# A change to a kernel

A Trainium2 kernel in raw Bass. Each change is traced through the code before it is run; then its result is given, and at the end why.

## The inputs

From the reference program:

~~~python
D_MODEL = 1024
BATCH = 1
SEQ = 1024
DEPTH = 1
GRID_W = 64
HEAD_DIM = 64
RW_HEADS = 4
RW_WIDTH = RW_HEADS * HEAD_DIM
RW_DECAY_RANK = 32
RW_ICLR_RANK = 32
RW_GATE_RANK = 64
RW_GN_EPS = 64e-5
NA_HEADS = 4
NA_WIDTH = NA_HEADS * HEAD_DIM
NA_WIN_ROWS = 8
NA_WIN_COLS = 16
MLA_HEADS = 8
MLA_Q_RANK = 256
MLA_KV_RANK = 128
MLA_NOPE_DIM = 64
MLA_ROPE_DIM = 32
MLA_V_DIM = 64
MLA_WIDTH = MLA_HEADS * MLA_V_DIM
ROPE_THETA = 10000.0
Q_BLOCK = 128
MIX_WIDTH = RW_WIDTH + NA_WIDTH + MLA_WIDTH
RW_IN = 3 * RW_WIDTH + 2 * RW_DECAY_RANK + 2 * RW_ICLR_RANK + RW_GATE_RANK
NA_IN = 3 * NA_WIDTH
MLA_IN = MLA_Q_RANK + MLA_KV_RANK + MLA_ROPE_DIM
IN_WIDTH = RW_IN + NA_IN + MLA_IN
D_FF = -(-8 * D_MODEL // (3 * 256)) * 256
DN_ALPHA = (2 * DEPTH) ** 0.25
DN_BETA = (8 * DEPTH) ** -0.25
LN_EPS = 1e-5
RMS_EPS = 1e-6
NEG_INF = -1e30
kernel_name = "hybrid_rwkv7_natten2d_mla_encoder"
~~~

The reference program's inputs, by name, type and shape:

~~~text
x: float32 [1, 1024, 1024]
ln_in_g: float32 [1024]
ln_in_b: float32 [1024]
w_in: float32 [1, 1024, 2144]
rw_mu: float32 [1, 2, 960]
rw_w0: float32 [1, 2, 256]
rw_w2: float32 [1, 2, 32, 256]
rw_a0: float32 [1, 2, 256]
rw_a2: float32 [1, 2, 32, 256]
rw_g2: float32 [1, 64, 256]
rw_k_k: float32 [1, 256]
rw_k_a: float32 [1, 256]
rw_r_k: float32 [1, 4, 64]
rw_gn_g: float32 [1, 256]
rw_gn_b: float32 [1, 256]
na_rpb: float32 [1, 4, 15, 31]
mla_q_norm_g: float32 [1, 256]
mla_w_q_b: float32 [1, 256, 768]
mla_kv_norm_g: float32 [1, 128]
mla_w_kv_b: float32 [1, 128, 1024]
w_out: float32 [1, 1024, 1024]
ln1_g: float32 [1, 1024]
ln1_b: float32 [1, 1024]
w_ffn_gate: float32 [1, 1024, 2816]
w_ffn_up: float32 [1, 1024, 2816]
w_ffn_down: float32 [1, 2816, 1024]
ln2_g: float32 [1, 1024]
ln2_b: float32 [1, 1024]
~~~

## The kernel

This version passes the check below. Parts that the changes do not touch are left out, as marked.

~~~python
from contextlib import ExitStack
import concourse.bass as bass
from concourse import mybir
F32 = mybir.dt.float32
F32R = mybir.dt.float32r
ALU = mybir.AluOpType
ACT = mybir.ActivationFunctionType
AX = mybir.AxisListType
ds = bass.ds
P = 128
T = 1024
D = 1024
# ... lines 13 to 17 left out
FT = D_FF // P
# ... lines 19 to 26 left out
C_ID, C_HEADS, C_ONES, C_REC_F, C_REC_B, C_BEFORE_F, C_BEFORE_B, C_LV = 0, 1, 2, 3, 4, 5, 6, 7
# ... lines 28 to 41 left out
HF = FT // 2
# ... lines 43 to 96 left out
def bank_plan():
# ... lines 98 to 102 left out
        elif kind in TOGETHER:
            banks[job] = (4 + turn[0], 6 + turn[1])
            turn = [1 - turn[0], 1 - turn[1]]
        elif kind in LEVEL_JOBS:
            banks[job] = (4 + 2 * d + turn[d],)
            turn[d] = 1 - turn[d]
        elif kind in ("A", "KR", "R"):
# ... lines 110 to 115 left out
    last, before = {}, {}
    for job in PLAN:
        before[job] = sorted({last[b] for b in banks[job] if b in last})
        last.update(dict.fromkeys(banks[job], job))
    return banks, before
# ... lines 121 to 135 left out
def hybrid_encoder(nc, a, out):
    with ExitStack() as ctx:
# ... lines 138 to 160 left out
        def cst(c, n=1):
            return consts[:, c * P:(c + n) * P]
        def pcol(name, i=0, rows=slice(0, P)):
# ... lines 164 to 166 left out
        ident = cst(C_ID)
# ... lines 168 to 192 left out
        def window(row):
            first = min(max(row - 4, 0), 8)
            return first, first - row + 7
# ... lines 196 to 209 left out
        inv_own = [[reg(HT0 + 7168 + 256 * b, 256) for b in range(2)],
                   [reg(guard_at + 2 * T + 128 + 256 * b, 256) for b in range(2)]]
        g_max = stats[:, 136:152].rearrange("p (b c) -> p b c", b=2)
        HEADS = 8
# ... lines 214 to 270 left out
        def at_chunk(d, i):
            j = i if d == 0 else NT - 1 - i
            return slice(P * j, P * j + P)
        def keys(tile, d, hp, i, e):
            return tile[64 * e:64 * e + 64, 2 * d + hp, at_chunk(d, i)]
        def quads(d, p):
            even, odd = slice(64 * p, 64 * p + 32), slice(64 * p + 32, 64 * p + 64)
            return (even, odd) if d == 0 else (odd, even)
        def halves_of(d):
            low, high = slice(0, 64), slice(64, 128)
# ... lines 281 to 283 left out
        own_block = cst(C_BLOCK).rearrange("p (k c) -> p k c", c=32).unsqueeze(1).to_broadcast([P, 4, 4, 32])
# ... lines 285 to 357 left out
        psum = ctx.enter_context(nc.psum_tensor("psum", [P, 8, HALF], F32))
        def bank(b, cols=HALF, rows=slice(0, P)):
            return psum[rows, b, 0:cols]
# ... lines 361 to 397 left out
        s_done, e_ready, g_done, g_max_ready, pv_done, inverted, o_ready = (
            sem("s_done"), sem("e_ready"), sem("g_done"), sem("g_max_ready"), sem("pv_done"),
            sem("inverted"), sem("o_ready"))
# ... lines 401 to 444 left out
            eng.wait_ge(left_sums, 3 * f + 3)
        def gate_loaded(eng, f):
            eng.wait_ge(weights_in[f % 2], 16 * (NM // 2 + (f + 1) % 2) + 16 * (f // 2 + 1))
        def up_loaded(eng, f):
            eng.wait_ge(weights_in[2 + f % 2], 16 * HEADS + 16 * (f // 2 + 1))
        def act_kept(eng, step, n):
            f = first_of(step) + n
            if f < BACK:
                eng.wait_ge(rows_in_place[f // 4], 32 + 64)
            else:
                eng.wait_ge(ff_ready, count_at(2, f, 1))
        def right_summed(eng, step):
            phase, f = step
            eng.wait_ge(right_sums, {1: max(2, 3 * f + 1), 2: 3 * HF + f + 1, 3: min(3 * f + 5, 3 * HF)}[phase])
        def one_count(phase, f):
            return 16 * ((phase // 2) * ((HF + 1 - f % 2) // 2) + f // 2 + 1)
        out_sem = sem("out_written")
        block = ctx.enter_context(nc.Block())
        @block.sync
        def _(sp):
            for t in range(NT):
                sp.dma_start(resid[:, t, :], a["x"][t]).then_inc(rows_in_place[t // 2], 16)
                if t == 0:
                    sp.dma_start(ident, a["consts"][:, 0:P]).then_inc(ident_in, 16)
            sp.dma_start(w_raw[0], a["w_in"][0]).then_inc(weights_in[0], 16)
            sp.dma_start(consts[:, P:], a["consts"][:, P:]).then_inc(const_in, 16)
            sp.dma_start(w_raw[1], a["w_in"][1]).then_inc(weights_in[1], 16)
            sp.dma_start(wv_raw, a["w_nv"]).then_inc(wv_in, 16)
            with sp.Fori(0, NM // 2 - 1) as i:
                for s in range(NSLOT):
                    sp.wait_ge(p_lo_ready, i * 2 + (s + 1))
                    sp.dma_start(w_raw[s], a["w_in"][i * 2 + (s + 2)]).then_inc(weights_in[s], 16)
            sp.wait_ge(p_lo_ready, NM - 2)
            sp.dma_start(w_raw[0], a["w_in"][NM - 1]).then_inc(weights_in[0], 16)
            sp.wait_ge(wv_lo_ready, 4)
            sp.dma_start(lora_w, a["lora"][:, 0:8, :]).then_inc(lora_in, 16)
            sp.wait_ge(vproj_done, NT)
            for hp in range(2):
                sp.dma_start(na_bias[hp], a["rpb"][:, hp]).then_inc(bias_in, 16)
            sp.dma_start(rope_sb, a["rope"]).then_inc(rope_in, 16)
            for b in range(2):
                sp.dma_start(w_q[b], a["w_q"][b]).then_inc(weights_in[2 + b], 16)
                sp.dma_start(w_kv[b], a["w_kv"][b]).then_inc(weights_in[2 + b], 16)
            def head_max(i, b):
                sp.wait_ge(mt_copied, 2 * i + (b + 1))
                sp.dma_start(q_raw[b][96:97, :], max_row[0:NT, b, :]).then_inc(max_in[b], 16)
            def head_weights(i, b):
                sp.wait_ge(pr_v, 2 * i + (b + 1))
# ... lines 493 to 499 stand in the diff
                             inv_dram[b:b + 1, :].partition_broadcast(64)).then_inc(scale_in, 16)
            head_max(0, 0)
            head_weights(0, 0)
            sp.wait_ge(na_inv_ready, 2)
            for g in range(4):
                e, q = g // 2, 32 * (g % 2)
                sp.dma_start(na_dram[e].rearrange("(n q) -> n q", q=64)[:, q:q + 32],
                             na_turned[32 * g:32 * g + 32, :]).then_inc(scale_out, 16)
            sp.wait_ge(scale_out, 64)
            for e in range(2):
                sp.dma_start(na_scale[64 * e:64 * e + 64].rearrange("p h t -> p (h t)"),
                             na_dram[e:e + 1, :].partition_broadcast(64)).then_inc(scale_in, 16)
            head_max(0, 1)
            sp.wait_ge(scale_in, 32)
            spread_sums(0, 0)
            head_weights(0, 1)
            with sp.Fori(0, HEADS // 2 - 2) as j:
                head_max(j + 1, 0)
                spread_sums(j, 1)
                head_weights(j + 1, 0)
                head_max(j + 1, 1)
                spread_sums(j + 1, 0)
                head_weights(j + 1, 1)
            head_max(HEADS // 2 - 1, 0)
            spread_sums(HEADS // 2 - 2, 1)
            head_max(HEADS // 2 - 1, 1)
            spread_sums(HEADS // 2 - 1, 0, last=True)
            sp.dma_start(gate_w, a["lora"][:, 8:10, :]).then_inc(lora_in, 16)
            sp.wait_ge(o_ready, HEADS + 1)
            spread_sums(HEADS // 2 - 1, 1, last=True)
            sp.wait_ge(gate_done, 2)
            sp.dma_start(reg(W_OUT_AT[2], 1024), a["w_out"][2]).then_inc(w_out_in[0], 16)
            sp.wait_ge(job_done, max(DONE_AT[j] for j in PLAN if j[3] < NT // 2))
            for k in W_OUT_EARLY:
                sp.dma_start(w_out_half(k, 0), a["w_out"][k, :, 0:HALF]).then_inc(w_out_in[0], 16)
            sp.wait_ge(out_v, len(DVE_JOBS))
            sp.dma_start(reg(W_OUT_AT[7], 1024), a["w_out"][7]).then_inc(w_out_in[1], 16)
            for k in W_OUT_EARLY:
                sp.dma_start(w_out_half(k, 1), a["w_out"][k, :, HALF:1024]).then_inc(w_out_in[2], 16)
            for k in range(2):
                sp.dma_start(reg(W_OUT_AT[k], 1024), a["w_out"][k]).then_inc(w_out_in[3], 16)
            sp.dma_start(reg(X0, 8192), resid_dram).then_inc(resid_in, 16)
            for f in range(2):
                sp.dma_start(raw_gate[f], a["w_gate"][f]).then_inc(weights_in[f], 16)
                sp.dma_start(raw_up[f], a["w_up"][f]).then_inc(weights_in[2 + f], 16)
            sp.wait_ge(gn_ms, 2)
            for b in range(2):
                sp.dma_start(ln1_rows[b], a["rows"][2 + b:3 + b, :].partition_broadcast(P)).then_inc(rows1_in, 16)
# ... lines 548 to 630 left out
        def _(pool):
# ... lines 632 to 639 left out
            for t in range(NT):
                pool.wait_ge(ln_tr, 8 * (t // 4 + 1))
                own.add(pool.tensor_tensor(resid[:, t, :], resid[:, t, :], g_row, ALU.mult))
                own.wait()
                pool.tensor_tensor(resid[:, t, :], resid[:, t, :], b_row, ALU.add).then_inc(resid_ready, 1)
            pool.wait_ge(resid_ready, NT)
            pool.dma_start(resid_dram, reg(X0, 8192)).then_inc(spilled, 16)
            def ones(b):
                pool.memset(k_hi[b][96:97, :].bitcast(F32), 1.0).then_inc(k_ones, 1)
                pool.wait_ge(k_ones, b + 1)
            pool.wait_ge(vproj_done, NT)
            own.add(pool.memset(q_diag[:, :, :], 0.0))
            own.wait()
            ones(0)
            pool.wait_ge(rope_in, 16)
            pool.wait_ge(lat_ready, 3)
            pool.tensor_tensor(k_turned[64:96, :], gate_sh[64:96], rope_sb[64:96, :], ALU.mult).then_inc(kpe_ready, 1)
            pool.tensor_tensor(e_ring[0][64:96, :], gate_sh[96:128], rope_sb[96:128, :], ALU.mult).then_inc(kpe_ready, 1)
            pool.wait_ge(kpe_ready, 2)
            pool.tensor_tensor(k_turned[64:96, :], k_turned[64:96, :], e_ring[0][64:96, :], ALU.add).then_inc(kpe_ready, 1)
            own.wait()
            pool.wait_ge(evac_a, NM + NSLOT)
            pool.wait_ge(evac_v, NM + NSLOT)
            for n in range(NU):
                row, hp = n // 2, n % 2
                if n >= 2:
                    pool.wait_ge(na_s_done, n - 1)
                for e in range(2):
                    rows = slice(64 * e, 64 * e + 64)
                    pool.tensor_copy(q_diag[rows, n % 2, 64 * e:64 * e + 64],
                                     proj[rows, M_NQ + hp, 1 + 64 * row:1 + 64 * row + 64]).then_inc(q_diag_ready, 1)
            pool.wait_ge(q_diag_ready, 2 * NU)
            pool.wait_ge(na_pv, NU)
            ones(1)
            pool.wait_ge(z_sig, 8)
            pool.wait_ge(kk_ready, 2)
            pool.wait_ge(s_done, 1)
            for q in range(4):
                hp = q % 2
                own.add(pool.tensor_tensor(Bt[:, q], Kt[:, q], kk[:, hp], ALU.mult))
                own.wait()
                own.add(pool.tensor_scalar(Bt[:, q], Bt[:, q], -1.0, None, ALU.mult))
                own.add(pool.tensor_scalar(Kt[:, q], Kt[:, q], pcol("k_a", hp), one_less_ka[:, hp:hp + 1],
                                           ALU.mult, ALU.add))
                own.wait()
                own.add(pool.tensor_tensor(Kt[:, q], Kt[:, q], k_sh[:, hp], ALU.mult))
                own.wait()
                pool.wait_ge(ex_ready, 4 * (q + 1))
                own.add(pool.tensor_tensor(Bt[:, q], Bt[:, q], half, ALU.mult))
# ... lines 689 to 695 stand in the diff
                    computed(pool, ("G", d, m - 2, i))
                elif i:
                    computed(pool, ("G", d, m + 2, i - 1))
                pool.tensor_tensor(Lev[d][m % 2], Araw[i % 2][d], four_heads(cst((C_LV if d == 0 else C_LVT) + m - 1)),
                                   ALU.mult).then_inc(lev_ready, 1)
            def turned_full(d, m, i):
                if m == 1:
                    pool.wait_ge(inv0_ready, 2 * i + d + 1)
                    if i:
                        computed(pool, ("D6", 0, 0, i - 1))
                else:
                    pool.wait_ge(xt_ready, XTC_AT[d, m - 1, i])
                pool.tensor_tensor(Xt[d].rearrange("p h (k c) -> p h k c", c=32), spread(Xtcs[i % 2][d]), own_block,
                                   ALU.mult).then_inc(xt_full, 1)
            def own_blocks(full, compact, which, i):
                for d in range(2):
                    pool.wait_ge(xt_ready, XTC_AT[d, 4, i])
                    rows64 = halves_of(d)[which]
                    for at in (rows64.start, rows64.start + 32):
                        rows = slice(at, at + 32)
                        pool.tensor_copy(full[d][rows, :, rows], compact[d][rows]).then_inc(xt_full, 1)
            for i in range(NT):
                if i:
                    pool.wait_ge(xt_full, OTHER_HALF_AT[i - 1])
                for m in range(1, 5):
                    for d in range(2):
                        level(d, m, i)
                    for d in range(2):
                        turned_full(d, m, i)
                pool.wait_ge(xt_full, XT_AT[1, 4, i])
                own_blocks(X, Xcs[i % 2], 1, i)
                own_blocks(Xt, Xtcs[i % 2], 0, i)
                own_blocks(X, Xcs[i % 2], 0, i)
            pool.wait_ge(rows1_in, 32)
            for t in range(NT):
                pool.wait_ge(ln_tr, 2 * KT + 8 * (t // 4 + 1))
                if t >= 4:
                    pool.wait_ge(ff_done, FF_AT[t - 2, 1])
                own.add(pool.tensor_tensor(resid[:, t, :], resid[:, t, :], ln1_rows[0], ALU.mult))
                own.wait()
                pool.tensor_tensor(resid[:, t, :], resid[:, t, :], ln1_rows[1], ALU.add).then_inc(resid_ready, 1)
        @block.scalar
        def _(act):
            def sd_in(hf):
                act.wait_ge(var_ready, hf + 1)
                act.activation(sd[:, 4 * hf:4 * hf + 4], mv[:, 4 * hf:4 * hf + 4, 1], ACT.Sqrt).then_inc(sd_ready, 1)
            def p_hi(j):
                act.wait_ge(weights_in[j % 2], 16 * (j // 2) + 16)
                act.activation(w_parts[j % 2][0], w_raw[j % 2], ACT.Copy).then_inc(p_hi_ready, 1)
# ... lines 745 to 765 left out
            act.sem_inc(evac_a, NSLOT)
# ... lines 767 to 878 left out
            def head_exps(i, b, ahead, ahead2, with_decays=False, last=False):
                for kt in range(NT):
                    if with_decays and kt in (2, 6):
                        decays(2 * b + kt // 4)
                    act.wait_ge(s_done, 16 * i + (8 * b + kt + 1))
                    if kt >= NE:
                        act.wait_ge(pv_done, 8 * i + (4 * b + (kt - NE) // 2 + 1))
                    at = 2 * (1 - kt % 2)
                    act.activation(halves(e_ring[kt % NE]), psum[:, at:at + 2, :], ACT.Exp, scale=MLA_SCALE).then_inc(e_ready, 1)
# ... lines 888 to 893 left out
                row = HEADS // 2 - 1 if last else i
# ... lines 895 to 900 left out
            act.sem_inc(o_ready, 1)
# ... lines 902 to 906 left out
            with act.Fori(0, HEADS // 2 - 2) as j:
                for b in range(2):
                    head_exps(j + 1, b, True, True)
            for b in range(2):
                head_exps(HEADS // 2 - 1, b, b == 0, False, last=True)
# ... lines 912 to 1088 left out
            for f in range(2, FT):
                last = f == FT - 1
                copy_part(f, 0)
                if not last:
# ... lines 1093 to 1095 left out
                if last:
# ... lines 1097 to 1102 left out
                if last:
# ... lines 1104 to 1108 left out
                if not last:
# ... lines 1110 to 1119 left out
        def _(v):
            own = Chain(v, dve)
            def normalise_in(hf):
# ... lines 1123 to 1132 left out
                own.add(v.reciprocal(rs[:, 4 * hf:4 * hf + 4], sd[:, 4 * hf:4 * hf + 4]))
# ... lines 1134 to 1155 left out
            v.sem_inc(evac_v, NSLOT)
# ... lines 1157 to 1164 left out
            def inverse_norm(hp):
# ... lines 1166 to 1168 left out
                own.add(v.reciprocal(key_norm[hp], key_norm[hp]))
# ... lines 1170 to 1201 left out
            def unit_latents(j):
                v.wait_ge(ms_sd, j + 1)
                own.add(v.reciprocal(lat_sq[j], lat_sq[j]))
# ... lines 1205 to 1217 left out
            for n, (first, each) in enumerate(((0, 4), (4, 3))):
                v.tensor_copy(v_sh[n][0:64], v_na[64:128, first:first + each, :]).then_inc(shifted, 1)
                v.tensor_copy(v_sh[n][64:128], v_na[0:64, first + 1:first + 1 + each, :]).then_inc(shifted, 1)
            v.wait_ge(bias_in, 32)
            keep = cst(C_COLS)[:, 0:64].unsqueeze(1).to_broadcast([P, NDR, 64])
            fill = cst(C_COLS)[:, 64:128].unsqueeze(1).to_broadcast([P, NDR, 64])
# ... lines 1224 to 1241 left out
            def queries_lo(i, b, bank0=0):
                v.wait_ge(q_nope, 2 * i + (b + 1))
                v.tensor_tensor(halves(q_lo[b][0:64, :]), psum[0:64, bank0:bank0 + 2, :], halves(q_hi[b][0:64, :]),
                                ALU.subtract).then_inc(q_split, 1)
            def keys_lo(i, b, at=5):
                v.wait_ge(k_nope, 2 * i + (b + 1))
                for hf in range(NH):
                    cols = slice(HALF * hf, HALF * hf + HALF)
                    ins = v.tensor_tensor(k_lo[b][0:64, cols], psum[64 * hf:64 * hf + 64, at, :], k_hi[b][0:64, cols], ALU.subtract)
                ins.then_inc(k_split, 1)
            def turned_queries_lo(i, b):
                v.wait_ge(q_rounded, 2 * i + (b + 1))
                v.tensor_tensor(q_lo[b][64:96, :], q_raw[b][64:96, :], q_hi[b][64:96, :], ALU.subtract).then_inc(q_split, 1)
            def turned_keys_hi(b):
                v.wait_ge(kpe_ready, 2 * b + 3)
                v.tensor_copy(k_hi[b][64:96, :], k_turned[64:96, :]).then_inc(kpe_ready, 1)
            def turned_keys_lo(b):
                v.wait_ge(kpe_ready, 2 * b + 4)
                v.tensor_tensor(k_lo[b][64:96, :], k_turned[64:96, :], k_hi[b][64:96, :], ALU.subtract).then_inc(kpe_ready, 1)
            def row_max(i, b, t, bank0=4):
                v.wait_ge(g_done, 16 * i + (8 * b + t + 1))
                v.tensor_reduce(g_max[:, b, t:t + 1], psum[:, bank0:bank0 + 2, :], AX.XY, ALU.max,
                                negate=True).then_inc(g_max_ready, 1)
            for n in range(NU):
                row, hp, b = n // 2, n % 2, n % 2
                dr = window(row)[1]
                v.wait_ge(na_s_done, n + 1)
                if n >= 2:
                    v.wait_ge(na_e_ready, n - 1)
                v.scalar_tensor_tensor(out=na_s[:, b], in0=bank(b), scalar=0.125,
                                       in1=na_bias[hp][:, dr:dr + 8, :].rearrange("p r c -> p (r c)"),
                                       op0=ALU.mult, op1=ALU.add).then_inc(na_s_biased, 1)
                v.wait_ge(na_s_biased, n + 1)
                v.tensor_reduce(na_max[:, b:b + 1], na_s[:, b], AX.X, ALU.max,
                                negate=True).then_inc(na_max_ready, 1)
                if n == 0:
                    turned_keys_hi(0)
                elif n == 1:
                    turned_keys_lo(0)
                elif Q_UNIT < n <= Q_UNIT + 3:
                    turn_queries(0, 0, n - Q_UNIT - 1, 6)
                elif n == Q_UNIT + 4:
                    queries_lo(0, 0, 6)
                elif n == Q_UNIT + 5:
                    turned_queries_lo(0, 0)
                elif n == K_UNIT + 2:
                    keys_lo(0, 0, 6)
                elif n - 1 in G_UNITS:
                    row_max(0, 0, G_UNITS.index(n - 1), 6)
# ... lines 1291 to 1304 stand in the diff
                    own.add(v.tensor_tensor_scan(x[:, c], cst(C_ONES), x[:, c], 0.0, ALU.mult, ALU.add))
                own.wait()
                own.add(v.tensor_scalar(middle[:, q], x[:, :, P - 1], -0.5, None, ALU.mult))
                own.wait()
                v.tensor_tensor(x, x, middle[:, q].unsqueeze(2).to_broadcast([P, NT, P]), ALU.add).then_inc(sums_ready, 1)
            def head_steps(i, b, ahead, beside):
                nxt = (i + (b + 1) // 2, (b + 1) % 2)
                for kt in range(NT):
                    if ahead and kt:
                        row_max(*nxt, kt - 1)
                    if ahead and kt == NT - 1:
                        row_max(*nxt, kt)
# ... lines 1317 to 1323 stand in the diff
                out = mix[:, ds(4 + i, 1), :].rearrange("p o c -> p (o c)")
                v.tensor_tensor(out, out, inv_row[last], ALU.mult)
            def scale_na(hp):
# ... lines 1327 to 1345 stand in the diff
            v.transpose(na_turned, na_sum).then_inc(na_inv_ready, 1)
            pair(0, None)
            with v.Fori(0, HEADS // 2 - 2) as j:
# ... lines 1349 to 1360 stand in the diff
            for q in range(4):
                hp = q % 2
                if q < 2:
                    v.tensor_tensor(by_chunk(At[:, q])[:, :, 0], by_chunk(kk[:, hp])[:, :, 0], lead[:, q],
                                    ALU.mult).then_inc(prods_ready, 1)
                    v.tensor_tensor(by_chunk(At[:, q])[:, :, 1:P], by_chunk(Rt[:, q])[:, :, 0:P - 1],
                                    by_chunk(kk[:, hp])[:, :, 1:P], ALU.mult).then_inc(prods_ready, 1)
                else:
                    v.tensor_tensor(At[:, q], Rt[:, q], kk[:, hp], ALU.mult).then_inc(prods_ready, 1)
                v.wait_ge(prods_ready, PRODS[q] - 1)
                v.tensor_tensor(Rt[:, q], Rt[:, q], r_sh[:, hp], ALU.mult).then_inc(prods_ready, 1)
                if q < 2:
                    v.wait_ge(prods_ready, PRODS[q])
                    v.scalar_tensor_tensor(out=bonus[:, hp], in0=Kt[:, q], scalar=pcol("r_k", hp), in1=Rt[:, q],
                                           op0=ALU.mult, op1=ALU.mult).then_inc(rk_ready, 1)
            for hp in range(2):
                v.wait_ge(bonus_done, hp + 1)
                v.tensor_tensor(halves(bonus[:, hp]), psum[:, 4 + 2 * hp:6 + 2 * hp, :], halves(v_sh2[:, hp]),
                                ALU.mult).then_inc(bonus_ready, 1)
            own.add(v.memset(sfac, 1.0))
            own.wait()
            own.add(v.tensor_tensor(sfac[:, 0:2, 0:NT - 1], gfac[:, 0:2, 0:NT - 1], gfac[:, 0:2, 1:NT], ALU.mult))
            for j in range(NT - 1):
                own.add(v.tensor_tensor(sfac[:, 2:4, j:j + 1], gfac[:, 2:4, NT - 1 - j:NT - j],
                                        gfac[:, 2:4, NT - 2 - j:NT - 1 - j], ALU.mult))
            own.wait()
            for ap in (y_out, *Zs, *X):
                v.memset(ap, 0.0).then_inc(y_cleared, 1)
            v.wait_ge(y_cleared, 5)
            for job in PLAN:
                kind, d, m, i = job
                if job in DVE_AT:
                    computed(v, job)
                b0 = BANKS[job][0]
                Xc, Xtc = Xcs[i % 2], Xtcs[i % 2]
                if kind == "A":
                    heads_of = two_banks(b0)
                    if i >= 2:
                        v.wait_ge(xt_full, OTHER_HALF_AT[i - 2])
                    v.wait_ge(out_a, ACT_AT[job])
                    for p in range(4):
                        rows = slice(32 * p, 32 * p + 32)
                        level0 = cst(C_OWN)[rows, 32 * d:32 * d + 32].unsqueeze(1).unsqueeze(1).to_broadcast([32, 2, 2, 32])
                        ins = v.tensor_tensor(Xtc[d][rows].rearrange("p (q e) c -> p e q c", e=2),
                                              heads_of[rows, :, 0:2, 32 * p:32 * p + 32], level0, ALU.mult)
                        if p < 3:
                            own.add(ins)
                    ins.then_inc(out_v, 1)
                    v.wait_ge(out_v, DVE_AT[job])
                    unit = cst(C_OWN)[:, 64:96].unsqueeze(1).to_broadcast([P, 4, 32])
# ... lines 1411 to 1433 left out
                elif kind == "KR":
                    heads_of = psum[:, b0:b0 + 2, :].rearrange("p e (q w t) -> p e q w t", q=2, w=2)
                    for w, dst, mask in ((0, KRm, (C_REC_F, C_REC_B)[d]), (1, KAm, (C_BEFORE_F, C_BEFORE_B)[d])):
                        ins = v.tensor_tensor(dst[d].rearrange("p (q e) t -> p e q t", e=2), heads_of[:, :, :, w, :],
                                              cst(mask).unsqueeze(1).unsqueeze(1).to_broadcast([P, 2, 2, P]), ALU.mult)
                    ins.then_inc(out_v, 1)
                elif kind == "R":
                    mask = (C_REC_F, C_REC_B)[d]
                    v.tensor_tensor(Rm[d].rearrange("p (q e) t -> p e q t", e=2), two_banks(b0)[:, :, 0:2, :],
                                    cst(mask).unsqueeze(1).unsqueeze(1).to_broadcast([P, 2, 2, P]),
                                    ALU.mult).then_inc(out_v, 1)
                    if d == 1 and i == 1:
                        scale_pair(HEADS // 2 - 1, last=True)
                elif kind == "S":
                    for e in range(2):
                        rows = slice(64 * e, 64 * e + 64)
# ... lines 1450 to 1466 left out
            for hp in range(2):
                v.wait_ge(gn_sd, hp + 1)
                own.add(v.reciprocal(Bt[:, hp], Bt[:, hp]))
# ... lines 1470 to 1483 left out
            def normalise1(hf):
                v.wait_ge(sd_ready, NH + hf + 1)
                own.add(v.reciprocal(rs[:, 4 * hf:4 * hf + 4], sd[:, 4 * hf:4 * hf + 4]))
# ... lines 1487 to 1496 left out
            def turned_lo(hf, n):
# ... lines 1498 to 1500 left out
                cols = slice(HALF * (k % 2), HALF * (k % 2) + HALF)
# ... lines 1502 to 1707 left out
            def add_product(phase, w, t):
# ... lines 1709 to 1713 left out
                if (phase, w) in ((0, 1), (2, 0), (2, 1)):
                    before = {(0, 1): x_read, (2, 0): y_read, (2, 1): x_read}[phase, w]
                    v.wait_ge(before, 4 * (phase // 2) + t + 1)
# ... lines 1717 to 1738 left out
            def scale2(t):
                v.wait_ge(sd_ready, 2 * NH + t + 1)
                own.add(v.reciprocal(rs[:, t:t + 1], sd[:, t:t + 1]))
# ... lines 1742 to 1745 left out
            for f in range(2, FT):
                last = f == FT - 1
                if not last:
# ... lines 1749 to 1753 left out
                if last:
# ... lines 1755 to 1759 left out
                if not last:
# ... lines 1761 to 1764 left out
                if last:
# ... lines 1766 to 1771 left out
                if not last:
# ... lines 1773 to 1821 left out
        def _(pe):
# ... lines 1823 to 1841 left out
            pe.sem_inc(proj_done, NSLOT)
# ... lines 1843 to 1848 left out
            def project(b, i, j):
# ... lines 1850 to 1853 left out
                for hf in range(NH):
                    cols = slice(hf * HALF, (hf + 1) * HALF)
# ... lines 1856 to 1885 left out
            for hp in range(2):
                pe.wait_ge(nrm_sq, hp + 1)
                over_channels(4 + 2 * hp, cst(C_HEADS), key_norm[hp]).then_inc(nrm_done, 1)
# ... lines 1889 to 1893 left out
            for j, tiles_of in enumerate(((0, 1), (2,))):
                pe.wait_ge(nrm_sd, j + 1)
                for hf in range(NH):
                    for n, m in enumerate(tiles_of):
                        mm = pe.matmul(bank(4 + 2 * j + hf), cst(C_ONES), lat_sq[m][:, hf * HALF:(hf + 1) * HALF],
# ... lines 1899 to 1914 left out
            def project_k(i, b, at=5):
                for hf in range(NH):
                    mm = pe.matmul(bank(at, rows=slice(64 * hf, 64 * hf + 64)), w_kv[b][:, 0:64],
                                   tok(M_CKV)[:, hf * HALF:(hf + 1) * HALF], start=True, stop=True, skip_group_check=True)
                mm.then_inc(pr_k, 1)
            def head_values(i, b, at=4):
                for t in range(NT):
                    for e in range(2):
                        first = t * P + 64 * e
                        mm = pe.matmul(psum[64 * e:64 * e + 64, at, 64 * t:64 * t + 64], tok(M_CKV)[:, first:first + 64],
# ... lines 1925 to 1943 left out
            for n in range(NU + 3):
                if n < NU:
                    row, hp, b = n // 2, n % 2, n % 2
                    first = window(row)[0]
# ... lines 1948 to 1950 left out
                    pe.matmul(bank(b), q_diag[:, b, :], proj[:, M_NK + hp, 1 + 64 * first:1 + 64 * first + HALF],
# ... lines 1952 to 1960 left out
                if n >= 3:
                    u = n - 3
                    row, hp, b = u // 2, u % 2, u % 2
                    first = window(row)[0]
                    pe.wait_ge(na_et_ready, u + 1)
                    if u >= 2:
                        pe.wait_ge(na_mixed, u - 1)
                    else:
                        pe.wait_ge(z_sig, 8)
                    for j in range(4):
                        at = first // 2 + j
                        vals = v_sh[at // 4][:, at % 4] if first % 2 else v_na[:, at]
                        for e in range(2):
                            mm = pe.matmul(psum[64 * e:64 * e + 64, 4 + b, 0:64], vals[:, hp * P + 64 * e:hp * P + 64 * e + 64],
                                           na_et[:, b, j * P + 64 * e:j * P + 64 * e + 64],
                                           start=(j == 0), stop=(j == 3), skip_group_check=True)
                    mm.then_inc(na_pv, 1)
                if n == Q_UNIT:
                    pe.wait_ge(lat_ready, 3)
                    project_q(0, 0, 6)
                elif n == K_UNIT:
                    pe.wait_ge(q_nope, 1)
                    pe.wait_ge(q_split, 1)
                    project_k(0, 0, 6)
                elif n == V_UNIT:
                    pe.wait_ge(k_nope, 1)
                    pe.wait_ge(k_split, 1)
                    head_values(0, 0, 6)
                elif n in G_UNITS:
                    pe.wait_ge(kpe_ready, 4)
                    guard(0, 0, G_UNITS.index(n), 6)
                elif n == G_UNITS[-1] + 2:
                    turn_max(0, 0, 6)
            pe.wait_ge(na_mixed, NU)
            def scores(i, b, kt, ahead):
                if kt == 0:
                    pe.wait_ge(max_ready, 2 * i + (b + 1))
                    pe.wait_ge(q_split, 4 * i + (2 * b + 2))
                    pe.wait_ge(k_split, 2 * i + (b + 1))
                if kt == 1:
                    pe.wait_ge(q_split, 4 * i + (2 * b + 2 + ahead))
                if kt >= 2:
                    pe.wait_ge(e_ready, 16 * i + (8 * b + kt - 1))
                keys_at = slice(kt * P, (kt + 1) * P)
                for n, (k_part, q_part, rows) in enumerate(((k_hi, q_hi, 97), (k_hi, q_lo, 96), (k_lo, q_hi, 96))):
                    for hf in range(NH):
                        mm = pe.matmul(bank(2 * (1 - kt % 2) + hf), k_part[b][0:rows, keys_at],
                                       q_part[b][0:rows, hf * HALF:(hf + 1) * HALF], start=(n == 0), stop=(n == 2))
                mm.then_inc(s_done, 1)
            def values(i, b, first):
                pe.wait_ge(e_ready, 16 * i + (8 * b + first + 2))
                if first == 0:
                    pe.wait_ge(o_ready, 2 * i + (b + 1))
                    pe.wait_ge(inverted, 2 * i + (b + 1))
                for kt in (first, first + 1):
                    for c in range(2):
                        for hf in range(NH):
                            rows = slice(64 * hf + 32 * c, 64 * hf + 32 * c + 32)
                            pe.matmul(bank(6, rows=rows), vh[b][:, kt, 32 * c:32 * c + 32],
                                      e_ring[kt % NE][:, hf * HALF:(hf + 1) * HALF],
# ... lines 2021 to 2027 stand in the diff
            def head(i, b, ahead, ahead2):
                nxt = (i + (b + 1) // 2, (b + 1) % 2)
                def ahead_guard(t):
                    if ahead:
                        guard(*nxt, t)
                scores(i, b, 0, ahead)
                scores(i, b, 1, ahead)
                ahead_guard(0)
                scores(i, b, 2, ahead)
                ahead_guard(1)
                scores(i, b, 3, ahead)
                ahead_guard(2)
                values(i, b, 0)
                ahead_guard(3)
                scores(i, b, 4, ahead)
                scores(i, b, 5, ahead)
                ahead_guard(4)
                values(i, b, 2)
                ahead_guard(5)
                scores(i, b, 6, ahead)
                ahead_guard(6)
                scores(i, b, 7, ahead)
                ahead_guard(7)
                values(i, b, 4)
                if ahead:
                    turn_max(*nxt)
                if ahead2:
                    pe.wait_ge(e_ready, 16 * i + (8 * b + 8))
                    project_q(i + 1, b)
                values(i, b, 6)
                if ahead2:
                    pe.wait_ge(mt_copied, 2 * nxt[0] + (nxt[1] + 1))
                    project_k(i + 1, b)
                    head_values(i + 1, b)
            project_q(0, 1)
            project_k(0, 1)
            head_values(0, 1)
            pe.wait_ge(mt_copied, 1)
            pe.wait_ge(kpe_ready, 7)
            pe.wait_ge(k_ones, 2)
            with pe.Fori(0, HEADS // 2 - 1) as i:
                for b in range(2):
                    head(i, b, True, True)
# ... lines 2071 to 2077 stand in the diff
            for hp in range(2):
                pe.wait_ge(rk_ready, hp + 1)
                pe.wait_ge(gate_ready, hp + 1)
                over_channels(4 + 2 * hp, cst(C_HEADS), bonus[:, hp]).then_inc(bonus_done, 1)
            for job in PLAN:
                kind, d, m, i = job
                banks = BANKS[job]
                for before in PREVIOUS[job]:
                    taken(pe, before)
                if job == PLAN[0]:
                    pe.wait_ge(bonus_ready, 2)
                b0 = banks[0]
                Xc, Xtc = Xcs[i % 2], Xtcs[i % 2]
                quarter = psum[:, b0, 0:P]
                if kind == "A":
                    for hp in range(2):
                        pe.wait_ge(kb_ready, 2 * d + hp + 1)
                        pe.wait_ge(prods_ready, PRODS[2 * d + hp])
                        for e in range(2):
                            mm = pe.matmul(psum[:, b0 + e, P * hp:P * hp + P], keys(At, d, hp, i, e), keys(Bt, d, hp, i, e),
                                           start=True, stop=True)
                elif kind == "KR":
                    for hp in range(2):
                        for e in range(2):
                            rows = slice(64 * e, 64 * e + 64)
                            both = prod[rows, ::3, 2 * d + hp, at_chunk(d, i)]
                            mm = pe.matmul(psum[:, b0 + e, 256 * hp:256 * hp + 256], keys(Kt, d, hp, i, e), both,
                                           start=True, stop=True)
                elif kind == "R":
                    for hp in range(2):
                        for e in range(2):
                            mm = pe.matmul(psum[:, b0 + e, P * hp:P * hp + P], keys(Bt, d, hp, i, e), keys(Rt, d, hp, i, e),
                                           start=True, stop=True)
                elif kind == "G":
                    if m == 1:
                        pe.wait_ge(inv0_ready, 2 * i + d + 1)
                    else:
                        taken(pe, ("E", d, m - 1, i))
                    pe.wait_ge(lev_ready, LEV_AT[d, m, i])
                    for h in range(4):
                        mm = pe.matmul(psum[32 * h:32 * h + 32, b0, 0:P], Xc[d][:, h, :], Lev[d][m % 2][:, h, :],
                                       start=True, stop=True, skip_group_check=True)
                elif kind in ("GT", "E"):
                    taken(pe, ("G" if kind == "GT" else "D", d, m, i))
                    mm = pe.transpose(quarter, (Gr if kind == "GT" else Dr)[d], ident)
                elif kind == "D":
                    taken(pe, ("GT", d, m, i))
                    pe.wait_ge(xt_full, XT_AT[d, m, i])
                    for h in range(4):
# ... lines 2127 to 2171 left out
                elif kind == "AX":
                    taken(pe, ("KR", d, 0, i))
                    taken(pe, ("V", d, 0, i))
                    for h in range(4):
                        for c in range(2):
                            rows = slice(64 * c, 64 * c + 64)
# ... lines 2178 to 2187 left out
                elif kind == "U":
# ... lines 2189 to 2191 left out
                    for h in range(4):
                        for c in range(2):
                            rows = slice(64 * c, 64 * c + 64)
# ... lines 2195 to 2197 left out
                elif kind == "Y":
# ... lines 2199 to 2203 left out
                    for hp in range(2):
                        cols = slice(P * hp, P * hp + P)
                        for last, (left, right) in enumerate(((Us, Rm), (tokv, KRm))):
                            for e in range(2):
                                rows = slice(64 * e, 64 * e + 64)
                                mm = pe.matmul(psum[rows, b0, cols], left[d][:, hp, rows], right[d][:, 2 * hp + e, :],
                                               start=False, stop=bool(last), skip_group_check=True)
                else:
                    taken(pe, ("U", d, 0, i))
                    taken(pe, ("tok", d, 0, i))
                    for hp in range(2):
                        cols = slice(P * hp, P * hp + P)
# ... lines 2216 to 2220 left out
            for hp in range(2):
                over_channels(2 * hp, cst(C_HEADS), y_out[:, hp]).then_inc(gn_mean, 1)
# ... lines 2223 to 2237 left out
            for hp in range(2):
                pe.wait_ge(gn_sq, hp + 1)
                over_channels(2 * hp, cst(C_HEADS), Bt[:, hp]).then_inc(gn_var, 1)
# ... lines 2241 to 2310 left out
            def down(p, t, first, last):
                phase, f, w = p
                hi, lo = left_parts(p)
                for n, (x, part) in enumerate(((hi, 0), (hi, 1), (lo, 0))):
                    mm = pe.matmul(bank(4 * w + t), x[:, t * P:(t + 1) * P], right_part(p, part), start=(first and n == 0),
                                   stop=(last and n == 2), skip_group_check=True)
                return mm
            for p in RING:
# ... lines 2319 to 2322 left out
                last = f == HF - 1
                for t in (range(3, -1, -1) if p == (0, 0, 1) else range(4)):
# ... lines 2325 to 2333 left out
                    mm = down(p, t, f == 0 and phase <= w, last)
                    if last:
                        mm.then_inc((x_done, y_done)[w], 1)
                if not last:
# ... lines 2338 to 2344 left out
def tables():
# ... lines 2346 to 2351 left out
    c[:, C_ONES] = 1
# ... lines 2353 to 2362 left out
    pair = (row // 2 == own // 2)
    c[:, C_OWN, 0:32] = pair & (row > own)
    c[:, C_OWN, 32:64] = pair & (row < own)
# ... lines 2366 to 2443 left out
~~~

## The check

Each version is built for the chip and then run in the instruction-level simulator with its race detector on. The run must end, and the outputs must be finite and agree with the reference within bounds. A version can fail by a data race, a semaphore race, a deadlock, NaN or inf, wrong values, a read of memory that it has not written, or a refusal by the build. The simulator fills memory that was never written with NaN and refuses most reads of bytes that still belong to an earlier tile. The race detector takes semaphore waits and drains, with what follows from them, as order. Queue order serves between TensorE's matmuls and transposes, except in the row-tile case below; on another engine it does not order a compute instruction's write after an earlier compute instruction's read, whatever the distance. It also counts as data races, when nothing orders them, two engines on one PSUM bank and 32-partition quadrant, reads included; two matmuls from different row tiles of one tiling mode into one bank and quadrant; and two Pool instructions in which different Q7 cores both read or both write the same 16 partitions, the cores being counted from each operand's start partition. A wait on an engine's compute instruction covers its earlier compute instructions. Most reads of SBUF or PSUM bytes last written under another tensor's name are refused, padding included.

## Change 1, to the kernel above

~~~diff
--- before.py
+++ after.py
@@ -493,7 +493,7 @@
                 sp.dma_start(w_q[b], a["w_q"][2 * i + (b + 2)]).then_inc(weights_in[2 + b], 16)
                 sp.dma_start(w_kv[b], a["w_kv"][2 * i + (b + 2)]).then_inc(weights_in[2 + b], 16)
             def spread_sums(i, b, last=False):
-                sp.wait_ge(inverted, 2 * i + (b + 2))
+                sp.wait_ge(inverted, 2 * i + (b + 3))
                 sp.dma_start(inv_dram[b].rearrange("(g c) -> g c", g=4), inv_own[last][b][0:P:32, :]).then_inc(scale_out, 16)
                 sp.wait_ge(scale_out, 32 * i + (64 + 16 * b + 16))
                 sp.dma_start(inv_row[last][64 * b:64 * b + 64, :],
@@ -689,7 +689,7 @@
                 own.wait()
                 pool.tensor_tensor(Kt[:, q], Kt[:, q], half, ALU.mult).then_inc(kb_ready, 1)
             pool.wait_ge(o_ready, HEADS + 1)
-            pool.wait_ge(inverted, HEADS + 1)
+            pool.wait_ge(inverted, HEADS + 2)
             def level(d, m, i):
                 pool.wait_ge(out_a, ACT_AT["A", d, 0, i])
                 if m >= 3:
@@ -1291,14 +1291,11 @@
             v.wait_ge(na_pv, NU)
             turned_keys_hi(1)
             turned_keys_lo(1)
-            def head_parts(i, b, before=False):
+            def head_parts(i, b):
                 for step in range(3):
                     turn_queries(i, b, step)
                 queries_lo(i, b)
                 keys_lo(i, b)
-                if before:
-                    invert(i - 1, b)
-                turned_queries_lo(i, b)
             def sums(q):
                 x = by_chunk(Rt[:, q])
                 for c in range(NT):
@@ -1317,7 +1314,7 @@
                     beside(kt)
             def invert(i, b, last=False):
                 v.wait_ge(pv_done, 8 * i + (4 * b + 4))
-                v.reciprocal(inv_own[last][b], bank(7, 256)).then_inc(inverted, 1)
+                v.reciprocal(inv_own[last][b], psum[:, 7, 256 * b:256 * b + 256]).then_inc(inverted, 1)
             def scale_pair(i, last=False):
                 v.wait_ge(scale_in, 32 * i + 64)
                 v.wait_ge(o_ready, 2 * i + 3)
@@ -1327,19 +1324,28 @@
                 v.wait_ge(scale_in, 32)
                 v.wait_ge(na_mixed, NU + hp)
                 v.tensor_tensor(mix[:, 2 + hp], mix[:, 2 + hp], na_scale[:, hp], ALU.mult).then_inc(na_mixed, 1)
-            def pair(i, before):
+            def pair(i, before, last=False):
                 for b in range(2):
                     def beside(kt):
+                        if kt == 2 and (before is not None or b):
+                            invert(*((i, 0) if b else (before, 1)))
+                        elif kt == 3 and (before is not None or b) and not (last and b):
+                            turned_queries_lo(*((i + 1, 0) if b else (i, 1)))
                         if before is None and kt % 4 == 1:
                             sums(2 * b + kt // 4)
-                        if before is None and b and kt % 4 == 3:
-                            scale_na(kt // 4)
-                        if before is not None and b == 0 and kt == 5:
+                        if before is None and b and kt in (5, 7):
+                            scale_na((kt - 5) // 2)
+                        if before is not None and b == 0 and kt == 6:
                             scale_pair(before)
+                    if last and b:
+                        invert(i, 0, last=True)
+                        continue
                     head_steps(i, b, True, beside)
-                    head_parts(i + 1, b, True)
-            v.sem_inc(inverted, 1)
+                    if not last:
+                        head_parts(i + 1, b)
+            v.sem_inc(inverted, 2)
             head_parts(0, 1)
+            turned_queries_lo(0, 1)
             v.wait_ge(na_e_ready, NU)
             v.reciprocal(na_sum, na_sum).then_inc(na_inv_ready, 1)
             v.wait_ge(na_inv_ready, 1)
@@ -1349,12 +1355,7 @@
                 own.enter(j, 4)
                 pair(j + 1, j)
                 own.leave(HEADS // 2 - 2)
-            def beside_last(kt):
-                if kt == 5:
-                    scale_pair(HEADS // 2 - 2)
-            head_steps(HEADS // 2 - 1, 0, True, beside_last)
-            invert(HEADS // 2 - 1, 0, last=True)
-            head_steps(HEADS // 2 - 1, 1, False, lambda kt: None)
+            pair(HEADS // 2 - 1, HEADS // 2 - 2, last=True)
             invert(HEADS // 2 - 1, 1, last=True)
             v.wait_ge(kb_ready, 4)
             v.wait_ge(ex_ready, 16)
@@ -2021,7 +2022,7 @@
                                       start=(kt == 0), stop=(kt == NT - 1), skip_group_check=True)
                 for kt in (first, first + 1):
                     for g in range(4):
-                        mm = pe.matmul(bank(7, 256, slice(32 * g, 32 * g + 32)), cst(C_ONES)[:, 0:32],
+                        mm = pe.matmul(psum[32 * g:32 * g + 32, 7, 256 * b:256 * b + 256], cst(C_ONES)[:, 0:32],
                                        e_ring[kt % NE][:, 256 * g:256 * g + 256],
                                        start=(kt == 0), stop=(kt == NT - 1), skip_group_check=True)
                 mm.then_inc(pv_done, 1)
@@ -2071,7 +2072,7 @@
             for b in range(2):
                 head(HEADS // 2 - 1, b, b == 0, False)
             pe.wait_ge(o_ready, HEADS + 1)
-            pe.wait_ge(inverted, HEADS + 1)
+            pe.wait_ge(inverted, HEADS + 2)
             pe.wait_ge(lora_in, 32)
             for hp in range(2):
                 over_channels(4 + 2 * hp, gate_w[:, hp, :], gate_sh).then_inc(gate_done, 1)
~~~

### Trace

1. The hunks in order.
 - `spread_sums`: the `inverted` wait goes from 2i+b+2 to 2i+b+3.
 - Pool: the wait before the levels goes from HEADS+1 to HEADS+2.
 - `head_parts`: loses `invert` and `turned_queries_lo`.
 - `invert`: reads `psum[:, 7, 256*b:256*b+256]` instead of columns 0 to 255 of bank 7.
 - `pair`: gains `last`. `invert` of the previous head moves to kt 2 of the next head's steps, and `turned_queries_lo` to kt 3. `scale_na` moves to kt 5 and 7, and `scale_pair` to kt 6.
 - Vector prologue: `sem_inc(inverted, 2)` replaces 1, and `turned_queries_lo(0, 1)` is added.
 - Vector tail: `pair(3, 2, last=True)` replaces the written-out last heads.
 - PE `values`: the sums go to columns 256b of bank 7.
 - PE tail: waits for HEADS+2.

2. Numbering of `inverted`. Let k = 2i+b. The semaphore starts at 2 and each `invert` adds 1, so after invert(k) it stands at k+3. `spread_sums` for head k waits for k+3, which is its own invert. For k=0 that is 3, for k=3 it is 6, for k=7 it is 10. The final waits ask for HEADS+2 = 10, which is 2+8, so all eight are covered. The shifted waits agree with the new start.

3. One wait on the same semaphore is not in the diff. In `values`, under `if first == 0`, stands `pe.wait_ge(inverted, 2 * i + (b + 1))`, that is k+1. Before the change the start was 1 and invert(k-1) gave k+1, so this wait covered the previous head's read. Now k+1 is reached by invert(k-2). For k=1 the wait asks for 2, which the initial `sem_inc` alone supplies. For k=4 it asks for 5, which invert(2) supplies, and invert(3) gives 6. For k=7 it asks for 8, supplied by invert(5). So values(k) no longer waits for invert(k-1).

4. Do the different columns make that safe? Head k-1 used columns 256(1-b) and head k writes columns 256b, so the bytes are disjoint. Both halves are 256 fp32 columns, 1 KiB each, of the same 2 KiB bank 7. The matmuls write partitions 32g to 32g+31 for g=0..3, and the reciprocal reads all 128 partitions, so every quadrant is shared. The Trainium skill's page on PSUM says a collision goes by bank and quadrant even with disjoint columns, so different columns close nothing. An order must be found elsewhere.

5. Where does invert(k-1) stand on Vector? In `head_steps` of head k: kt=1 runs row_max(k+1, 0), and kt=2 runs row_max(k+1, 1) then `beside(2)`, which is `invert`. kt=3 runs row_max(k+1, 2). On PE, head k issues scores 0, 1, guard 0, scores 2, guard 1, scores 3, guard 2, `values(i, b, 0)`, then guard 3. The guard body is left out. If guard t reuses banks 4 and 5 after row_max t-1, guard 2 requires row_max(k+1, 1), which is issued before invert(k-1). Only guard 3 would require row_max(k+1, 2), which lies after the invert, and guard 3 comes after the first values. So this chain stops one step short of ordering the read.

6. The remaining waits before the first values of head 1.
 - `e_ready` 8+0+2 = 10 comes from ScalarE's exps 0 and 1 of head 1. Those wait for `s_done`, and for `pv_done` only from kt >= NE.
 - `o_ready` 2 comes from ScalarE's output of head 0. Its lines are left out, but `scale_pair` applies the inverse to `mix` later, after `o_ready`, so the printed data flow gives that output no need of `inverted`.
 - `max_ready` of head 1 follows `head_max(0, 1)`, which SP issues before `spread_sums(0, 0)`, so it carries no invert(0).
 - `q_split` 4 and 5 come from turned_queries_lo(0,1) and queries_lo(1,0), both before invert(0).
 - `k_split` for head 1 is earlier still.
 None orders the read first.

7. The opposite order: invert(0) waits for `pv_done` 4, the last values group of head 0. Nothing there waits for head 1's values. Thus Vector's read of bank 7 in invert(0) and PE's ones matmuls of head 1 are unordered both ways. This repeats for k=2..7. In the last head the invert(3,0) is issued directly, again without PE waiting for it.

8. The other moved pieces. Q(k) is queries_lo and T(k) is turned_queries_lo. The sequence is Q0, T0, Q1, T1 = 4, then Q2 = 5 in head 0, T2 = 6 at kt 3 of head 1, Q3 = 7. Head k's waits of 2k+2 and 2k+3 read 4 and 5 for head 1, and 6 and 7 for head 2, and match T(k) and Q(k+1). The last head takes T7 at kt 3 of head 6 and asks 16, since `ahead` is false. Counts Q0..Q7 and T0..T7 make 16.

9. Is there a stall on SP? spread_sums(k-1) now waits for kt 2 of head k. head_max(k) stands before it and is already issued, and head_max(k+1) is needed only by head k+1. head_weights(1,0) waits behind spread_sums(0,1), which opens at kt 2 of head 2, while PE needs those weights at the end of head 2. No cycle shows. Reuse of `inv_own[0][b]` holds too: invert(i,0) follows scale_pair(i-1) at kt 6 of the even head, and invert(i-1,1) follows scale_pair(i-2) in the preceding pair.

10. Do the two heads' sums spoil each other's accumulation? `start=(kt == 0)` of head k clears written bits for the whole bank, but head k-1 has finished its eight kt passes on the same PE queue, and its data stay. Values would come out right where no collision occurs.

11. Weighing: the counts, the SP order and the column split are consistent, so neither a hang nor wrong numbers is expected first. The wait in `values`, now one head weaker, leaves Vector's `reciprocal` on bank 7 and TensorE's sums into bank 7 without an order, on all four quadrants. Only an unseen ScalarE or guard wait could restore it. The forecast is a data race report on PSUM bank 7, first between invert of head 0 and values of head 1.

Verdict before the run: it fails with a data race (chance of passing: 5 in 100).

### Result

The version failed with a data race.

~~~text
PsumBankConflict: PSUM bank conflict (core 0): PE WRITE(psum) and the earlier DVE READ(psum) both use PSUM bank 7, partitions 0-31, and nothing orders them: the earlier instruction is DVE instruction #281 and engine PE is only synchronized with DVE instructions through #280.
Prior Instruction I-4526 : DVE Reciprocal wait:S[pv_done]>=4 out=[dt.float32@arena_set+38944:[[50080, 128], [1, 256]]] in=[dt.float32@psum_set+3584:[[4096, 128], [1, 256]]]  update:S[inverted]++1
Current Instruction I-8849 :  PE Matmult out=[dt.float32@psum_set+3840:[[4096, 32], [1, 256]]] in=[dt.float32@arena_set+42144:[[50080, 128], [1, 256]], dt.float32@consts_set+256:[[2304, 128], [1, 32]]] start_tensor_calc=True stop_tensor_calc=False tile_size=(128, 32) tile_position=(0, 0) 
~~~

## Trying a fix

Step 3 found it: in `values`, the wait on `inverted` for 2i+b+1 kept its number while the start rose to 2. The message is heads 0 and 1: DVE #281, waiting for `pv_done` 4, reads bank 7 at 3584; PE writes at 3840, partitions 0-31, covered only through #280.

~~~diff
--- before.py
+++ after.py
@@ -2013,5 +2013,5 @@
                 if first == 0:
                     pe.wait_ge(o_ready, 2 * i + (b + 1))
-                    pe.wait_ge(inverted, 2 * i + (b + 1))
+                    pe.wait_ge(inverted, 2 * i + (b + 2))
                 for kt in (first, first + 1):
                     for c in range(2):
~~~

With k = 2i+b, `values` now waits for k+2, reached by the inverse of head k-1; head 0 passes on the initial 2. The new risk is a cycle: Vector reaches that inverse after row maximum 1 of the next head, whose guard 1 PE issues before `values(i, b, 0)`, and its own wait needs only head k-1's sums. The last head inverts directly. What remains is a fault in left-out lines that the first report hid. Chance of passing: 86 in 100.

The patched version passed the check.

The run confirms that the raised wait removes the reported race and closes no cycle in the simulator; the patched version was not run on a chip. The patch cures the fault. It gives up an overlap: the bank 6 matmuls of `values` stand behind the wait too, though the inverse reads only bank 7. The wait could stand between the two loops. The forecast's cycle argument rests in part on the left-out guard body.

## Why change 1 failed

The Trainium skill's page on PSUM gives the rule: two engines on one bank and 32-partition quadrant collide, disjoint columns included. Before the change the count started at 1, so the same wait in `values` asked for the previous head's inverse and kept its read ahead of the new sums. A chip would be harmed if the two accesses overlap in time (not run): the PSUM page measures `PSUM_COLLISION`, status 1004 and wrong read data for a VectorE read overlapping a TensorE write, disjoint columns included.

The trace in hindsight. Steps 3 and 4 decided it, and a recount agrees with both. Step 5 rested on the left-out guard body, and step 6 partly on left-out ScalarE lines. The failing run settles both doubts for the reported pair: no unseen wait orders the read, and synchronization ends at the instruction just before it, which likely is the row maximum 1. That the race repeats in the other heads was not shown by the run, which reported one pair. No second fault was named; the patched version keeps the `inverted` start of 2, the SP waits, the `q_split` order and the column split that steps 2, 8, 9 and 10 cleared, and it passed.

To carry over. When a semaphore's starting value is raised, recount every wait on it, including those outside the diff, for which increment now meets each. Splitting columns within one PSUM bank does not replace an order between VectorE and TensorE where the two share a 32-partition quadrant.
